# Reordering of the mixer tail: sample-state updates, output transposes, layer norm and output projection, with a new PSUM bank assignment

A Trainium2 kernel in raw Bass, reviewed for correctness before it was run.

## The reference

~~~python
import math
import jax, jax.numpy as jnp
from jax import lax
import numpy as np
D_MODEL = 1024
BATCH = 1
SEQ = 256
DEPTH = 2
DEC_BATCH = 8
DEC_SEQ = 4
PAST_LEN = 2048
PAGE_SIZE = 128
D_MIX = D_MODEL
W_A = D_MIX // 4
NH_A = 4
HD_A = W_A // NH_A
CONV_A = 4
LRU_C = 8.0
W_B = D_MIX // 4
CONV_B = 31
W_C = D_MIX // 2
NH_C = 8
HD_C = W_C // NH_C
RET_CHUNK = 128
ROPE_BASE = 10000.0
N_GROUPS = 4
EXPERTS_PER_GROUP = 8
N_EXPERTS = N_GROUPS * EXPERTS_PER_GROUP
TOP_K = 2
D_EXPERT = D_MODEL // 4
D_IN = 2 * W_A + 2 * W_B + 4 * W_C
EPS = 1e-6
kernel_name = "hymba_style_lru_conv_retention_hmoe_step"
def rmsnorm(x, g):
    xf = x.astype(jnp.float32)
    y = xf * lax.rsqrt(jnp.mean(xf * xf, axis=-1, keepdims=True) + EPS)
    return (y * g.astype(jnp.float32)).astype(x.dtype)
def layernorm_f32(x, g, b):
    mu = jnp.mean(x, axis=-1, keepdims=True)
    xc = x - mu
    var = jnp.mean(xc * xc, axis=-1, keepdims=True)
    return xc * lax.rsqrt(var + EPS) * g.astype(jnp.float32) + b.astype(jnp.float32)
def causal_dwconv(x, buf, w, b):
    xp = jnp.concatenate([buf.astype(x.dtype), x], axis=1)
    y = lax.conv_general_dilated(xp, w[:, None, :].astype(x.dtype), window_strides=(1,), padding='VALID',
                                 dimension_numbers=('NWC', 'WIO', 'NWC'), feature_group_count=x.shape[-1])
    return y + b.astype(x.dtype), xp[:, -(w.shape[0] - 1):]
def rglru(xc, h0, wa, ba, wx, bx, lam):
    B, T, W = xc.shape
    xf = xc.astype(jnp.float32)
    xh = xf.reshape(B, T, NH_A, HD_A)
    r = jax.nn.sigmoid(jnp.einsum('bthi,hij->bthj', xh, wa.astype(jnp.float32)).reshape(B, T, W) + ba.astype(jnp.float32))
    i = jax.nn.sigmoid(jnp.einsum('bthi,hij->bthj', xh, wx.astype(jnp.float32)).reshape(B, T, W) + bx.astype(jnp.float32))
    log_a = -LRU_C * r * jax.nn.softplus(-lam.astype(jnp.float32))
    a = jnp.exp(log_a)
    bterm = jnp.sqrt(-jnp.expm1(2.0 * log_a)) * (i * xf)
    bterm = bterm.at[:, 0].add(a[:, 0] * h0.astype(jnp.float32))
    def combine(c1, c2):
        a1, b1 = c1
        a2, b2 = c2
        return a1 * a2, a2 * b1 + b2
    _, h = lax.associative_scan(combine, (a, bterm), axis=1)
    return h, h[:, -1]
def rope(x, pos):
    half = x.shape[-1] // 2
    inv = ROPE_BASE ** (-jnp.arange(half, dtype=jnp.float32) / half)
    ang = pos.astype(jnp.float32)[:, None] * inv[None, :]
    cos = jnp.cos(ang)[None, :, None, :]
    sin = jnp.sin(ang)[None, :, None, :]
    x1, x2 = x[..., :half], x[..., half:]
    return jnp.concatenate([x1 * cos - x2 * sin, x1 * sin + x2 * cos], axis=-1)
def retention(q, k, v, S0, chunk):
    B, T, H, D = q.shape
    N = T // chunk
    log_g = jnp.log1p(-jnp.exp2(-5.0 - jnp.arange(H, dtype=jnp.float32)))
    idx = jnp.arange(chunk, dtype=jnp.float32)
    diff = idx[:, None] - idx[None, :]
    causal = diff >= 0
    dmat = jnp.where(causal[None], jnp.exp(jnp.where(causal, diff, 0.0)[None] * log_g[:, None, None]), 0.0)
    xi = jnp.exp((idx + 1.0)[None, :] * log_g[:, None])
    zeta = jnp.exp((chunk - 1.0 - idx)[None, :] * log_g[:, None])
    g_chunk = jnp.exp(chunk * log_g)
    def to_chunks(t):
        return t.reshape(B, N, chunk, H, D).transpose(1, 0, 3, 2, 4)
    def step(S, qkv):
        qc, kc, vc = qkv
        inner = jnp.einsum('bhid,bhjd->bhij', qc, kc) * dmat
        o = jnp.einsum('bhij,bhjd->bhid', inner, vc) + jnp.einsum('bhid,bhde->bhie', qc, S) * xi[None, :, :, None]
        S_new = g_chunk[None, :, None, None] * S + jnp.einsum('bhjd,bhje->bhde', kc * zeta[None, :, :, None], vc)
        return S_new, o
    S_last, o = lax.scan(step, S0.astype(jnp.float32), (to_chunks(q), to_chunks(k), to_chunks(v)))
    o = o.transpose(1, 0, 3, 2, 4).reshape(B, T, H, D)
    return o, S_last
def hier_moe(x, wg, bg, we, be, w1, w3, w2):
    B, T, D = x.shape
    xt = x.reshape(B * T, D)
    xf = xt.astype(jnp.float32)
    pg = jax.nn.softmax(xf @ wg.astype(jnp.float32) + bg.astype(jnp.float32), axis=-1)
    g_sel = jnp.argmax(pg, axis=-1)
    p_top = jnp.take_along_axis(pg, g_sel[:, None], axis=-1)
    le = (xf @ we.astype(jnp.float32) + be.astype(jnp.float32)).reshape(-1, N_GROUPS, EXPERTS_PER_GROUP)
    le_sel = jnp.take_along_axis(le, g_sel[:, None, None], axis=1)[:, 0]
    top_v, top_i = lax.top_k(le_sel, TOP_K)
    pe = jax.nn.softmax(top_v, axis=-1)
    eid = g_sel[:, None] * EXPERTS_PER_GROUP + top_i
    gates = jnp.sum(jax.nn.one_hot(eid, N_EXPERTS, dtype=jnp.float32) * (p_top * pe)[..., None], axis=1)
    def expert(acc, params):
        w1e, w3e, w2e, ge = params
        h = jax.nn.silu(xt @ w1e) * (xt @ w3e)
        return acc + ge[:, None] * (h @ w2e).astype(jnp.float32), None
    y, _ = lax.scan(expert, jnp.zeros((B * T, D), jnp.float32), (w1, w3, w2, gates.T))
    return y.astype(x.dtype).reshape(B, T, D)
def setup_inputs(seed: int = 0) -> dict:
    key = jax.random.key(seed)
    ks = jax.random.split(key, 40)
    nrm = lambda k, shape, s: jax.random.normal(k, shape, jnp.float32) * s
    a0 = jax.random.uniform(ks[14], (DEPTH, W_A), jnp.float32, 0.9, 0.999)
    return {
        "x_prompt": nrm(ks[0], (BATCH, SEQ, D_MODEL), 1.0),
        "x_sample": nrm(ks[1], (DEC_BATCH, DEC_SEQ, D_MODEL), 1.0),
        "state_lru_h": nrm(ks[2], (DEPTH, DEC_BATCH, W_A), 0.5),
        "state_lru_conv": nrm(ks[3], (DEPTH, DEC_BATCH, CONV_A - 1, W_A), 1.0),
        "state_conv": nrm(ks[4], (DEPTH, DEC_BATCH, CONV_B - 1, W_B), 0.5),
        "state_ret": nrm(ks[5], (DEPTH, DEC_BATCH, NH_C, HD_C, HD_C), 2.0),
        "norm_mix_g": 1.0 + nrm(ks[6], (DEPTH, D_MODEL), 0.01),
        "norm_ffn_g": 1.0 + nrm(ks[7], (DEPTH, D_MODEL), 0.01),
        "final_norm_g": 1.0 + nrm(ks[8], (D_MODEL,), 0.01),
        "w_in": nrm(ks[9], (DEPTH, D_MODEL, D_IN), D_MODEL ** -0.5),
        "lru_conv_w": nrm(ks[10], (DEPTH, CONV_A, W_A), CONV_A ** -0.5),
        "lru_conv_b": nrm(ks[11], (DEPTH, W_A), 0.02),
        "lru_wa": nrm(ks[12], (DEPTH, NH_A, HD_A, HD_A), HD_A ** -0.5),
        "lru_ba": nrm(ks[13], (DEPTH, W_A), 0.1),
        "lru_wx": nrm(ks[15], (DEPTH, NH_A, HD_A, HD_A), HD_A ** -0.5),
        "lru_bx": nrm(ks[16], (DEPTH, W_A), 0.1),
        "lru_lambda": jnp.log(a0) - jnp.log1p(-a0),
        "cm_dw_w": nrm(ks[17], (DEPTH, CONV_B, W_B), CONV_B ** -0.5),
        "cm_dw_b": nrm(ks[18], (DEPTH, W_B), 0.02),
        "cm_ln_g": 1.0 + nrm(ks[19], (DEPTH, W_B), 0.01),
        "cm_ln_b": nrm(ks[20], (DEPTH, W_B), 0.02),
        "ret_norm_g": 1.0 + nrm(ks[21], (DEPTH, W_C), 0.01),
        "w_out": nrm(ks[22], (DEPTH, D_MIX, D_MODEL), D_MIX ** -0.5),
        "moe_w_group": nrm(ks[23], (DEPTH, D_MODEL, N_GROUPS), D_MODEL ** -0.5),
        "moe_b_group": nrm(ks[24], (DEPTH, N_GROUPS), 0.01),
        "moe_w_expert": nrm(ks[25], (DEPTH, D_MODEL, N_EXPERTS), D_MODEL ** -0.5),
        "moe_b_expert": nrm(ks[26], (DEPTH, N_EXPERTS), 0.01),
        "moe_w1": nrm(ks[27], (DEPTH, N_EXPERTS, D_MODEL, D_EXPERT), D_MODEL ** -0.5),
        "moe_w3": nrm(ks[28], (DEPTH, N_EXPERTS, D_MODEL, D_EXPERT), D_MODEL ** -0.5),
        "moe_w2": nrm(ks[29], (DEPTH, N_EXPERTS, D_EXPERT, D_MODEL), D_EXPERT ** -0.5),
    }
def reference(x_prompt, x_sample, state_lru_h, state_lru_conv, state_conv, state_ret,
              norm_mix_g, norm_ffn_g, final_norm_g, w_in, lru_conv_w, lru_conv_b,
              lru_wa, lru_ba, lru_wx, lru_bx, lru_lambda, cm_dw_w, cm_dw_b, cm_ln_g, cm_ln_b,
              ret_norm_g, w_out, moe_w_group, moe_b_group, moe_w_expert, moe_b_expert,
              moe_w1, moe_w3, moe_w2):
    splits = [W_A, 2 * W_A, 2 * W_A + 2 * W_B, 2 * W_A + 2 * W_B + W_C,
              2 * W_A + 2 * W_B + 2 * W_C, 2 * W_A + 2 * W_B + 3 * W_C]
    def layer(x, h0, buf_a, buf_b, S0, pos, l):
        Bn, T, _ = x.shape
        u = rmsnorm(x, norm_mix_g[l])
        proj = u @ w_in[l]
        a_gate, a_x, b_in, c_q, c_k, c_v, c_g = jnp.split(proj, splits, axis=-1)
        xa, nbuf_a = causal_dwconv(a_x, buf_a, lru_conv_w[l], lru_conv_b[l])
        ha, h_last = rglru(xa, h0, lru_wa[l], lru_ba[l], lru_wx[l], lru_bx[l], lru_lambda[l])
        out_a = jax.nn.gelu(a_gate.astype(jnp.float32)) * ha
        glu = b_in[..., :W_B] * jax.nn.sigmoid(b_in[..., W_B:])
        cb, nbuf_b = causal_dwconv(glu, buf_b, cm_dw_w[l], cm_dw_b[l])
        out_b = jax.nn.silu(layernorm_f32(cb.astype(jnp.float32), cm_ln_g[l], cm_ln_b[l]))
        q = rope(c_q.reshape(Bn, T, NH_C, HD_C).astype(jnp.float32), pos)
        k = rope(c_k.reshape(Bn, T, NH_C, HD_C).astype(jnp.float32), pos) * (HD_C ** -0.5)
        v = c_v.reshape(Bn, T, NH_C, HD_C).astype(jnp.float32)
        o, S_last = retention(q, k, v, S0, math.gcd(T, RET_CHUNK))
        mu = jnp.mean(o, axis=-1, keepdims=True)
        oc = o - mu
        o = oc * lax.rsqrt(jnp.mean(oc * oc, axis=-1, keepdims=True) + EPS)
        o = o.reshape(Bn, T, W_C) * ret_norm_g[l].astype(jnp.float32)
        out_c = jax.nn.silu(c_g.astype(jnp.float32)) * o
        mix = jnp.concatenate([out_a, out_b, out_c], axis=-1).astype(x.dtype) @ w_out[l]
        x = x + mix
        x = x + hier_moe(rmsnorm(x, norm_ffn_g[l]), moe_w_group[l], moe_b_group[l], moe_w_expert[l],
                         moe_b_expert[l], moe_w1[l], moe_w3[l], moe_w2[l])
        return x, h_last, nbuf_a, nbuf_b, S_last
    Bp, Tp, _ = x_prompt.shape
    Bs, Ts, _ = x_sample.shape
    pos_p = jnp.arange(Tp, dtype=jnp.int32)
    pos_s = PAST_LEN + jnp.arange(Ts, dtype=jnp.int32)
    xp, xs = x_prompt, x_sample
    p_h, p_ca, p_cb, p_S = [], [], [], []
    s_h, s_ca, s_cb, s_S = [], [], [], []
    for l in range(DEPTH):
        xp, h, ca, cb, S = layer(xp, jnp.zeros((Bp, W_A), jnp.float32),
                                 jnp.zeros((Bp, CONV_A - 1, W_A), xp.dtype),
                                 jnp.zeros((Bp, CONV_B - 1, W_B), xp.dtype),
                                 jnp.zeros((Bp, NH_C, HD_C, HD_C), jnp.float32), pos_p, l)
        p_h.append(h); p_ca.append(ca); p_cb.append(cb); p_S.append(S)
        xs, h, ca, cb, S = layer(xs, state_lru_h[l], state_lru_conv[l], state_conv[l], state_ret[l], pos_s, l)
        s_h.append(h); s_ca.append(ca); s_cb.append(cb); s_S.append(S)
    y_prompt = rmsnorm(xp, final_norm_g)
    y_sample = rmsnorm(xs, final_norm_g)
    return (y_prompt, y_sample,
            jnp.stack(p_h), jnp.stack(p_ca), jnp.stack(p_cb), jnp.stack(p_S),
            jnp.stack(s_h), jnp.stack(s_ca), jnp.stack(s_cb), jnp.stack(s_S))
_drawn_inputs = setup_inputs
def setup_inputs(seed=0):
    import zlib
    import numpy as np
    out = dict(_drawn_inputs(seed))
    spreads = {}
    factors = {'final_norm_g': 200.0,
     'cm_ln_g': 49.094,
     'ret_norm_g': 41.504,
     'cm_ln_b': 23.281,
     'moe_b_group': 35.09,
     'moe_b_expert': 21.832,
     'norm_ffn_g': 7.857,
     'lru_ba': 2.811}
    for name, (base, spread) in spreads.items():
        noise = np.random.default_rng([zlib.crc32(name.encode()), seed]).standard_normal(out[name].shape)
        drawn = base * np.exp(spread * noise) if base else spread * noise
        out[name] = __import__('jax').numpy.asarray(drawn.astype(out[name].dtype))
    for name, factor in factors.items():
        out[name] = (out[name] * factor).astype(out[name].dtype)
    return out
~~~

## The kernel before

This version passed the check below.

Parts that the change does not touch are left out, as marked.

~~~python
from contextlib import ExitStack
import numpy as np
import concourse.bass as bass
from concourse import mybir
F32 = mybir.dt.float32
BF16 = mybir.dt.bfloat16
U32 = mybir.dt.uint32
I32 = mybir.dt.int32
ALU = mybir.AluOpType
ACT = mybir.ActivationFunctionType
AX = mybir.AxisListType.X
DEPTH, D, SEQ, NB, DT = 2, 1024, 256, 8, 4
NT = SEQ + NB * DT
TILES = [(0, 128), (128, 128), (256, 32)]
KT = D // 128
W_A = W_B = 256
CONV_A, CONV_B = 4, 31
NH, HD = 8, 64
NG, EPG = 4, 8
NE = NG * EPG
FE = 256
EPS = 1e-6
PAST = 2048
SLOTS = 64
OVER = 8
NBLK = NE + OVER
OUTSIDE = 2048
NPAIR = NE // 2
BIG = 1.0e30
LA, LS = 3 + SEQ, 3 + DT
LB, LT = 30 + SEQ, 30 + DT
SCAN = SEQ + NB * (DT + 1)
PARAMS = [("cw", CONV_A * 2), ("cb", 2), ("ba", 2), ("bx", 2), ("lam", 2), ("dw", CONV_B * 2),
          ("db", 2), ("lg", 2), ("lb", 2), ("rg", 4)]
PCOL, _n = {}, 0
for _name, _k in PARAMS:
    PCOL[_name] = _n
    _n += _k
NPRM = _n
CONSTS = [("ident", 128), ("upper", 128), ("dmat", 1024), ("dmats", 256), ("xi", 8), ("zeta", 8),
# ... lines 41 to 47 left out
NCONST = _n
def constants():
# ... lines 50 to 80 left out
    inv = (np.float32(10000.0) ** (-np.arange(half, dtype=np.float32) / np.float32(half))).astype(np.float32)
    pos = np.zeros((128, 3), np.float32)
    pos[:, 0], pos[:, 1] = p, p + 128
    pos[:32, 2] = PAST + s % DT
    ang = (pos[:, :, None] * inv[None, None, :]).astype(np.float32).astype(np.float64)
    put("cos", np.cos(ang))
    put("sin", np.sin(ang))
    e = np.arange(NE)
    put("iota", np.tile(np.arange(128), (128, 1)))
    put("first", np.tile(SLOTS * np.arange(NBLK), (128, 1)))
    put("ovc", np.tile(SLOTS * (NE - 1 - e), (128, 1)))
    put("thr", np.tile(SLOTS * (1 + np.arange(4)), (128, 1)))
    put("iotaj", np.tile(np.arange(OVER), (128, 1)))
    put("desc", np.tile(NG - np.arange(NG), (128, 1)))
    put("vals", (2 * (p[:, None, None] + 128 * np.arange(3)[None, :, None]) + np.arange(2) - OUTSIDE).reshape(128, 6))
    return c
def bank_plan():
    jobs = [("n1t0a", 0), ("n1t0b", 1), ("n1t1a", 2), ("n1t1b", 3), ("n1t2a", 0)]
    jobs += [(f"b{c}", 4 + c % 4) for c in range(4)] + [("sa", 1), ("sc", 2)]
    jobs += [(f"b{c}", 4 + c % 4) for c in range(4, 8)]
    jobs += [("q0", 0), ("k0", 1), ("s2", 2), ("gr0", 7), ("gi0", 3), ("gr1", 4), ("gi1", 5),
             ("tq0", 6), ("tk0", 7), ("q1", 0), ("tq2", 3), ("tk2", 4), ("st", 5), ("k1", 1),
             ("in0e", 5), ("in0o", 6), ("v0", 7), ("tq1", 3), ("S0", 4), ("tk1", 5), ("inse", 0), ("inso", 6),
             ("v1", 2), ("in1e", 1), ("in1o", 3), ("o0", 7), ("x1e", 4), ("x1o", 5), ("g0", 0), ("o1", 2),
             ("S1", 6), ("lnm", 4), ("xse", 1), ("xso", 3), ("os", 7), ("lnv", 2), ("g1", 5), ("ht", 6),
             ("to0", 0), ("to1", 1), ("su0", 3), ("su1", 4), ("su2", 6), ("su3", 7), ("to2", 2)]
    jobs += [("w00", 0), ("w01", 1), ("w10", 3), ("w11", 4), ("n2t0a", 5), ("n2t0b", 6), ("w2", 7),
             ("n2t1a", 2), ("n2t1b", 0), ("n2t2a", 1)]
    jobs += [("lgT", 3), ("lg", 2), ("cum", 5), ("tab", 6)]
    return jobs
PLACE = (1, 3, 2)
GROUPS = NE // 4
BANK, PER_BANK = {}, [0] * 8
for _name, _b in bank_plan():
    assert _name not in BANK
    BANK[_name] = (_b, PER_BANK[_b])
    PER_BANK[_b] += 1
EXPERT_BASE = list(PER_BANK)
EXPERT_TURN = [2, 2, 4, 4, 2, 2, 6, 4]
PER_BANK = [n + GROUPS * k for n, k in zip(PER_BANK, EXPERT_TURN)]
OUTS = [(SEQ, D), (NB * DT, D), (DEPTH, 1, W_A), (DEPTH, 1, CONV_A - 1, W_A), (DEPTH, 1, CONV_B - 1, W_B),
        (DEPTH, 1, NH, HD, HD), (DEPTH, NB, W_A), (DEPTH, NB, CONV_A - 1, W_A),
        (DEPTH, NB, CONV_B - 1, W_B), (DEPTH, NB, NH, HD, HD)]
class Own:
    def __init__(self, eng, sem):
        self.eng, self.sem, self.n = eng, sem, 0
    def __call__(self, ins):
        ins.then_inc(self.sem, 1)
        self.n += 1
        return self.n
    def wait(self, n=None):
        self.eng.wait_ge(self.sem, self.n if n is None else n)
def build(nc, ins, outs):
    (x_prompt, x_sample, st_lru_h, st_lru_conv, st_conv, st_ret, g_mix, g_ffn, g_fin, w_in, p_cw, p_cb,
     w_a, p_ba, w_x, p_bx, p_lam, p_dw, p_db, p_lg, p_lb, p_rg, w_out, w_grp, b_grp, w_exp, b_exp,
     w1, w3, w2, cst) = ins
    (y_prompt, y_sample, o_lru_h, o_lru_conv, o_conv, o_ret, s_lru_h, s_lru_conv, s_conv, s_ret) = outs
    params = [(p_cw, "cw"), (p_cb, "cb"), (p_ba, "ba"), (p_bx, "bx"), (p_lam, "lam"), (p_dw, "dw"),
              (p_db, "db"), (p_lg, "lg"), (p_lb, "lb"), (p_rg, "rg")]
    xn_dram = nc.dram_tensor("xn_scratch", (NT, D), F32, kind="Internal").ap()
    with ExitStack() as ctx:
        def sb(name, shape, dt=F32):
            return ctx.enter_context(nc.sbuf_tensor(name, shape, dt))
        def sem(name):
            return ctx.enter_context(nc.semaphore(name))
        ring = sb("ring", [128, 12, 2048])
        x = sb("x", [128, 3, D])
        uT = sb("uT", [128, KT * NT])
        mixT = sb("mixT", [128, KT, NT])
        rows = sb("rows", [128, 2, D])
        arena = sb("arena", [128, 4096])
        const = sb("const", [128, NCONST])
        qT = sb("qT", [128, 4, NT])
        kT = sb("kT", [128, 4, NT])
        kr = sb("kr", [128, 3, 512])
        v = sb("v", [128, 3, 512])
        sg = sb("sg", [128, 3, 512])
# ... lines 158 to 164 left out
        tt = sb("tt", [128, 2, 512])
        S1 = sb("S1", [128, 4, HD])
        bd = sb("bd", [128, 2, 2, 128])
        prm = sb("prm", [128, DEPTH, NPRM])
        wr = sb("wr", [128, KT, NG + NE])
        gmx = sb("gmx", [128, DEPTH, KT])
# ... lines 171 to 183 left out
        psum = ctx.enter_context(nc.psum_tensor("psum", [128, 8, 512], F32))
# ... lines 185 to 190 left out
        AG, XA = arena[:, 0:576], arena[:, 576:1152]
        RG, RI = arena[:, 1152:1728], arena[:, 1744:2320]
        IG = arena[:, 2320:2896]
        HS = arena[:, 1152:1744].rearrange("p (c n) -> p c n", c=2)
# ... lines 195 to 204 left out
        P = rows[:, :, :].rearrange("p c (q m i) -> p c q m i", q=2, m=4)
# ... lines 206 to 253 left out
        def ssa(a):
            return a[:, :, SEQ:SCAN].rearrange("p c (b t) -> p c b t", b=NB)
        def bc(a, shape):
            return a.to_broadcast(shape)
        bank_full = [sem(f"bank_full{b}") for b in range(8)]
# ... lines 259 to 286 left out
        O = [{n: sem(f"ov{l}_{n}") for n in ("w", "idx", "gath", "xT", "xTe", "h", "he", "hT", "th", "tm", "hTe",
# ... lines 288 to 333 left out
        def _(sp):
# ... lines 335 to 358 left out
            def expert2(l, it, u):
                e = 4 * it + u
                sp.dma_start(ring[:, 3 * u + 2, :].rearrange("p (f d) -> p f d", f=2),
                             w2[l, e].rearrange("(f p) d -> p f d", p=128)).then_inc(granule_in[3 * u + 2], 16)
            for l in range(DEPTH):
                for g in range(12):
# ... lines 365 to 397 left out
                for f in range(2):
                    sp.dma_start(spare_w2[f], w2[l, NE - 1, 128 * f:128 * f + 128, :]).then_inc(spare2_in, 16)
                for it in range(1, GROUPS):
                    for pair in range(2):
# ... lines 402 to 411 left out
                with sp.If(n > 0):
                    with sp.Fori(0, n) as j:
# ... lines 414 to 416 left out
                        sp.dma_start(ring[:, 2, :].rearrange("p (f d) -> p f d", f=2),
                                     w2[l, bass.ds(e, 1)].rearrange("o (f p) d -> p (o f) d", p=128)).then_inc(O[l]["w"], 16)
                        sp.wait_ge(O[l]["done"], j + 1)
                        sp.sem_inc(O[l]["seen"], 1)
# ... lines 421 to 430 left out
        def _(pe):
# ... lines 432 to 438 left out
            def transpose(out, in_, n):
                return pe.transpose(out, in_, ident[0:n, 0:n])
            def norm(l, s, t):
                n = TILES[t][1]
                pe.wait_ge(rows_ready, 6 * l + 3 * s + t + 1)
# ... lines 444 to 462 left out
            for l in range(DEPTH):
# ... lines 464 to 490 left out
                def project_samples():
# ... lines 492 to 494 left out
                    for k in range(KT):
                        for h in range(4):
                            w = ring[:, 4 + 2 * h:6 + 2 * h, :].rearrange("p g (k c) -> p g k c", k=KT)
                            i = pe.matmul(b[32 * h:32 * h + 32, :], uTk[:, k, SEQ:NT], w[:, :, k, :], start=k == 0, stop=k == KT - 1,
                                          skip_group_check=True)
                    done(i, "s2")
                def gates(name, which, c):
# ... lines 502 to 504 left out
                    b = start(l, name)
                    done(pe.matmul(b[:, 0:NT], bd[:, which, c, :], XA[:, NT * c:NT * c + NT], start=True, stop=True), name)
                def turn(name, t):
                    o, n = TILES[t]
                    src, s, k = (tt[:, 0, :], qr_ready, 3 * l + PLACE[t]) if name[1] == "q" else (kr[:, t, :], kr_ready, 3 * l + PLACE[t])
                    pe.wait_ge(s, k)
                    b = start(l, name)[:, 0:4 * n].rearrange("p (m t) -> p m t", m=4)
# ... lines 512 to 514 left out
                def inner(c):
                    o, n = TILES[c]
                    freed(pe, l, f"tk{c}")
                    nm = [f"in{c}e", f"in{c}o"] if c < 2 else ["inse", "inso"]
                    b = [start(l, z)[0:n, 0:4 * n].rearrange("p (m t) -> p m t", m=4) for z in nm]
                    for m in range(4):
                        for q in range(2):
                            h = slice(64 * q, 64 * q + 64)
                            i = pe.matmul(b[q][:, m, :], kT[h, m, o:o + n], qT[h, m, o:o + n], start=True, stop=True)
                            if m == 3:
                                done(i, nm[q])
                def state(c):
                    freed(pe, l, f"v{c}")
                    pe.wait_ge(kz_ready, 3 * l + PLACE[c])
                    b = start(l, f"S{c}")[:, 0:256].rearrange("p (m e) -> p m e", m=4)
                    for m in range(4):
                        for q in range(2):
                            h = 64 * (2 * m + q)
                            i = pe.matmul(b[64 * q:64 * q + 64, m, :], kr[:, c, h:h + 64], v[:, c, h:h + 64], start=True, stop=True,
                                          skip_group_check=True)
                    done(i, f"S{c}")
                def inside(c):
                    freed(pe, l, f"in{c}e")
                    freed(pe, l, f"in{c}o")
                    freed(pe, l, f"v{c}")
                    b = start(l, f"o{c}")
                    for m in range(4):
                        for q in range(2):
                            h = 64 * (2 * m + q)
                            i = pe.matmul(b[:, h:h + 64], P[:, c, q, m, :], v[:, c, h:h + 64], start=True, stop=True)
                    done(i, f"o{c}")
                def mean(name):
                    b = start(l, name)
                    for c in range(2):
                        i = pe.matmul(b[:, 0:NT], ones[:, :], cb[:, NT * c:NT * c + NT], start=c == 0, stop=c == 1)
                    done(i, name)
                def turn_out(t):
                    o, n = TILES[t]
                    pe.wait_ge(oc_ready, 3 * l + t + 1)
                    b = start(l, f"to{t}")[:, 0:4 * n].rearrange("p (m t) -> p m t", m=4)
                    for m in range(4):
                        i = transpose(b[:, m, :], sg[0:n, t, 128 * m:128 * m + 128], n)
                    done(i, f"to{t}")
                project("q0", 4, 0)
                project("k0", 6, 0)
                project_samples()
                gates("gr0", 0, 0)
                gates("gi0", 1, 0)
                gates("gr1", 0, 1)
                gates("gi1", 1, 1)
                turn("tq0", 0)
                turn("tk0", 0)
                project("q1", 4, 1)
                turn("tq2", 2)
                turn("tk2", 2)
                pe.wait_ge(stage_ready, l + 1)
                b = start(l, "st")
                for c in range(4):
                    i = transpose(b[0:64, 128 * c:128 * c + 128], stg[:, c, :], 128)
                done(i, "st")
                project("k1", 6, 1)
                inner(0)
                project("v0", 8, 0)
                turn("tq1", 1)
                state(0)
                turn("tk1", 1)
                inner(2)
                project("v1", 8, 1)
# ... lines 583 to 586 left out
                for m in range(4):
                    for q in range(2):
                        h = slice(64 * q, 64 * q + 64)
                        i = pe.matmul(b[q][:, m, :], qT[h, m, 128:256], S1[h, m, :], start=True, stop=True)
                        if m == 3:
                            done(i, ("x1e", "x1o")[q])
                project("g0", 10, 0)
                inside(1)
                state(1)
                pe.wait_ge(conv_ready, l + 1)
                mean("lnm")
                pe.wait_ge(s0_in, 128 * (l + 1))
                b = [start(l, z) for z in ("xse", "xso")]
                for m in range(4):
                    for q in range(2):
                        h = slice(64 * q, 64 * q + 64)
                        i = pe.matmul(b[q][32 * m:32 * m + 32, :], qT[h, m, SEQ:NT], S0[h, m, :, :], start=True, stop=True,
                                      skip_group_check=True)
                        if m == 3:
                            done(i, ("xse", "xso")[q])
                freed(pe, l, "inse")
                freed(pe, l, "inso")
                freed(pe, l, "s2")
                b = start(l, "os")[:, 0:128].rearrange("p (q e) -> p q e", q=2)
                for m in range(4):
                    for q in range(2):
                        h = 64 * (2 * m + q)
                        i = pe.matmul(b[32 * m:32 * m + 32, q, :], ps_[0:32, q, m, :], v[0:32, 2, h:h + 64], start=True, stop=True,
                                      skip_group_check=True)
                done(i, "os")
                pe.wait_ge(ln_sq, l + 1)
                mean("lnv")
                project("g1", 10, 1)
                pe.wait_ge(h_ready, l + 1)
                b = start(l, "ht")
                for c in range(2):
                    i = transpose(b[0:9, 128 * c:128 * c + 128], hst[:, c, :], 128)
                done(i, "ht")
                turn_out(0)
                turn_out(1)
                pe.wait_ge(kz_ready, 3 * l + PLACE[2])
                for m in range(4):
                    pe.wait_ge(vx_ready, 4 * l + m + 1)
                    b = start(l, f"su{m}")
                    for q in range(2):
                        h = 64 * (2 * m + q)
                        i = pe.matmul(b[64 * q:64 * q + 64, :], kr[0:32, 2, h:h + 64], Vx[:, m % 2, q, :, :], start=True, stop=True,
                                      skip_group_check=True)
                    done(i, f"su{m}")
                turn_out(2)
                pe.wait_ge(mixa_done, l + 1)
                pe.wait_ge(mixb_done, l + 1)
                for t in range(2):
                    freed(pe, l, f"to{t}")
                    for h in range(2):
                        for g in (8 + 2 * h, 9 + 2 * h):
                            granule(pe, l, g, "out")
                        w = ring[:, 8 + 2 * h:10 + 2 * h, :].rearrange("p g (k c) -> p g k c", k=KT)
                        b = start(l, f"w{t}{h}")
                        for k in range(KT):
                            i = pe.matmul(b, mixT[:, k, 128 * t:128 * t + 128], w[:, :, k, :], start=k == 0, stop=k == KT - 1)
                        done(i, f"w{t}{h}")
                norm(l, 1, 0)
                freed(pe, l, "to2")
                b = start(l, "w2")
                for k in range(KT):
                    for q in range(4):
                        w = ring[:, 8 + q, :].rearrange("p (k c) -> p k c", k=KT)
                        i = pe.matmul(b[32 * q:32 * q + 32, 0:256], mixT[:, k, SEQ:NT], w[:, k, :], start=k == 0,
                                      stop=k == KT - 1, skip_group_check=True)
                done(i, "w2")
                norm(l, 1, 1)
                def logits(o, n):
                    for k in range(KT):
                        i = pe.matmul(bank("lgT")[0:NG + NE, o:o + n], wr[:, k, :], uTk[:, k, o:o + n], start=k == 0, stop=k == KT - 1)
                    return i
                pe.wait_ge(wr_in, 32 * (l + 1))
                freed(pe, l, "n2t0b")
                start(l, "lgT")
                logits(0, 128)
                norm(l, 1, 2)
                freed(pe, l, "n2t2a")
                done(logits(128, NT - 128), "lgT")
                freed(pe, l, "lgT")
                b = start(l, "lg")[:, 0:3 * (NG + NE)].rearrange("p (t e) -> p t e", t=3)
                for t, (o, n) in enumerate(TILES):
                    i = transpose(b[0:n, t, :], lgT[:, o:o + n], NG + NE)
                done(i, "lg")
                pe.wait_ge(osum_ready, l + 1)
                b = start(l, "cum")[:, 0:128].rearrange("p (t e) -> p t e", t=4)
                for t in range(4):
                    for s in range(min(t, 2) + 1):
                        n = TILES[s][1]
                        i = pe.matmul(b[:, t, :], (upb if s == t else onesb)[0:n, :], osumb[0:n, s, :], start=s == 0,
                                      stop=s == min(t, 2))
                done(i, "cum")
                b = start(l, "tab")[:, 0:2 * NBLK]
                for t, (o, n) in enumerate(TILES):
                    pe.wait_ge(mark_ready, 3 * l + t + 1)
                    for k in range(2):
# ... lines 687 to 703 left out
                def up(u, it, spare=False):
# ... lines 705 to 714 left out
                    for k in range(KT):
                        for j in range(2):
                            i = pe.matmul(b[64 * j:64 * j + 64, 0:FE], xsT[:, u // 2, k, s], w[j][:, k, :], start=k == 0,
                                          stop=k == KT - 1, skip_group_check=True)
                    finish(i, "h", u)
                def turn_h(u, it):
# ... lines 721 to 822 left out
        def _(dve):
# ... lines 824 to 827 left out
            T = dve.tensor_tensor
            S = dve.tensor_scalar
            STT = dve.scalar_tensor_tensor
# ... lines 831 to 838 left out
            def parameters():
# ... lines 840 to 862 left out
                dve.wait_ge(prm_ready, 2)
            def scaled(l, s, t):
                n = TILES[t][1]
                dve.wait_ge(rms_ready, 6 * l + 3 * s + t + 1)
# ... lines 867 to 871 left out
                S(rows[0:n, t % 2, :], x[0:n, t, :], rec[0:n, t:t + 1], None, ALU.mult).then_inc(rows_ready, 1)
            def turned(l, s, t):
                g = (gmx, gff)[s]
                o, n = TILES[t]
# ... lines 876 to 880 left out
            for l in range(DEPTH):
# ... lines 882 to 975 left out
                def rotate_q(t, name="", lo=0):
                    if t:
                        full(dve, l, ("", "tq2", "tq0")[t])
                    rotate(name or f"q{t}", t, tt[0:TILES[t][1], 0, :], lo, "cos", "sin", TILES[t][1], qr_ready)
                    dve.wait_ge(qr_ready, 3 * l + PLACE[t])
                def rotate_k(t, name="", lo=0):
                    rotate(name or f"k{t}", t, kr[0:TILES[t][1], t, :], lo, "cos", "sin", TILES[t][1], kr_ready)
                    dve.wait_ge(kr_ready, 3 * l + PLACE[t])
                def gate_v(t):
                    n = TILES[t][1]
                    name = f"g{t}" if t < 2 else "s2"
# ... lines 987 to 989 left out
                def mask_scores(c):
                    for q in range(2):
# ... lines 992 to 998 left out
                        free(i, name)
                def group_norm(src, n, H, t, dst=None):
                    mu, va = st_mu[0:n, 0:H], st_va[0:n, 0:H]
                    sq = tt[0:n, 1, 0:H * HD].rearrange("p (h e) -> p h e", h=H)
# ... lines 1003 to 1009 left out
                    do(T(src if dst is None else dst, src, bc(va.unsqueeze(2), [n, H, HD]), ALU.mult))
                def gated(t, src):
                    n = TILES[t][1]
                    freed(dve, l, f"g{t}" if t < 2 else "s2")
# ... lines 1014 to 1042 left out
                dve.wait_ge(gelu_ready, l + 1)
                m0 = mixT[:, 0:2, :].rearrange("p c t -> p (c t)")
                do(STT(m0, m0, 1.0, AG, ALU.add, ALU.mult))
                own(STT(spr(mixT[:, 0:2, :]), spr(mixT[:, 0:2, :]), 0.5, spr(HS), ALU.mult, ALU.mult))
                for c in range(2):
                    ms = mixT[:, c, SEQ:NT].rearrange("p (b t) -> p b t", b=NB)
                    own(STT(ms, ms, 0.5, ssa(HS)[:, c, :, 1:5], ALU.mult, ALU.mult))
                own(dve.tensor_copy(hst[:, :, 0:1], HS[:, :, SEQ - 1:SEQ]))
# ... lines 1051 to 1053 left out
                own.wait()
                dve.sem_inc(mixa_done, 1)
                taps(12, 15)
                full(dve, l, "S0")
                if l:
                    dve.wait_ge(ret_out, 32 * l)
                free(dve.tensor_copy(S1[:, :, :], bank("S0")[:, 0:256].rearrange("p (m e) -> p m e", m=4)), "S0")
                mask_scores(2)
                taps(15, 24)
# ... lines 1063 to 1066 left out
                freed(dve, l, "o0")
                group_norm(tt[:, 0, :].rearrange("p (h e) -> p h e", h=NH), 128, NH, 0)
                taps(24, CONV_B)
                own.wait()
                dve.sem_inc(conv_ready, 1)
                gate_v(0)
                gated(0, tt[:, 0, :])
                t3 = tt[:, 0, :].rearrange("p (m q e) -> p m q e", m=4, q=2)
                for q in range(2):
# ... lines 1076 to 1078 left out
                    free(T(t3[:, :, q, :], bank(name)[:, 0:256].rearrange("p (m e) -> p m e", m=4),
                           bc(xi.unsqueeze(2), [128, 4, HD]), ALU.mult), name)
                    freed(dve, l, name)
                full(dve, l, "o1")
                free(T(tt[:, 0, :], tt[:, 0, :], bank("o1"), ALU.add), "o1")
                freed(dve, l, "o1")
                full(dve, l, "lnm")
                for c in range(2):
                    i = T(xc[:, NT * c:NT * c + NT], cb[:, NT * c:NT * c + NT], bank("lnm")[:, 0:NT], ALU.subtract)
                    free(i, "lnm") if c else own(i)
                group_norm(tt[:, 0, :].rearrange("p (h e) -> p h e", h=NH), 128, NH, 1, normed1.rearrange("p (h e) -> p h e", h=NH))
                do(T(S1[:, :, :], S1[:, :, :], bc(C("gch").unsqueeze(2), [128, 4, HD]), ALU.mult))
                full(dve, l, "S1")
                free(T(S1[:, :, :], S1[:, :, :], bank("S1")[:, 0:256].rearrange("p (m e) -> p m e", m=4), ALU.add), "S1")
                for q in range(2):
                    name = ("xse", "xso")[q]
                    full(dve, l, name)
                    free(T(tt[:, q, :].rearrange("p (b e) -> p b e", b=NB), bank(name).rearrange("p (b e) -> p b e", b=NB),
                           bc(C("cmask")[:, 8 * q:8 * q + 8].unsqueeze(2), [128, NB, HD]), ALU.mult), name)
                    freed(dve, l, name)
                for q in range(2):
                    own(dve.tensor_reduce(osm[:, q, :], tt[:, q, :].rearrange("p (b e) -> p e b", b=NB), AX, ALU.add))
                own.wait()
                full(dve, l, "os")
                free(T(osm[:, :, :], osm[:, :, :], bank("os")[:, 0:128].rearrange("p (q e) -> p q e", q=2), ALU.add), "os")
                freed(dve, l, "os")
                freed(dve, l, "lnv")
                do(dve.reciprocal(rs[:, :], rs[:, :]))
                do(T(xc[:, :].rearrange("p (c t) -> p c t", c=2), xc[:, :].rearrange("p (c t) -> p c t", c=2),
                     bc(rs[:, :].unsqueeze(1), [128, 2, NT]), ALU.mult))
                for c in range(2):
                    S(xc[:, NT * c:NT * c + NT], xc[:, NT * c:NT * c + NT], P_(l, "lg", c), P_(l, "lb", c), ALU.mult, ALU.add).then_inc(ln_arg, 1)
                group_norm(osm[:, :, :], 128, 2, 2)
                dve.sem_inc(os_norm, 1)
                gate_v(1)
                gated(1, normed1)
                def turned_out(t):
                    o, n = TILES[t]
                    name = f"to{t}"
                    full(dve, l, name)
                    free(T(mixT[:, 4:8, o:o + n], bank(name)[:, 0:4 * n].rearrange("p (m t) -> p m t", m=4),
                           bc(prm[:, l, PCOL["rg"]:PCOL["rg"] + 4].unsqueeze(2), [128, 4, n]), ALU.mult), name)
                turned_out(0)
                turned_out(1)
                dve.wait_ge(os_packed, l + 1)
                gated(2, tt[0:32, 0, :])
                dve.wait_ge(ln_tanh, l + 1)
                STT(mixT[:, 2:4, :].rearrange("p c t -> p (c t)"), cb[:, :], 1.0, xc[:, :], ALU.add, ALU.mult).then_inc(mixb_done, 1)
                for m in range(4):
                    name = f"su{m}"
                    full(dve, l, name)
                    s = S0[:, m, :, :].rearrange("p b e -> p (b e)")
                    free(STT(s, s, C("gst")[:, m:m + 1], bank(name), ALU.mult, ALU.add), name)
                turned_out(2)
                for t in range(2):
                    for h in range(2):
                        name = f"w{t}{h}"
                        full(dve, l, name)
                        s = x[:, t, 512 * h:512 * h + 512]
                        free(T(s, s, bank(name), ALU.add), name)
                    if t:
                        scaled(l, 1, 0)
                turned(l, 1, 0)
                scaled(l, 1, 1)
                full(dve, l, "w2")
                for q in range(4):
                    s = x[0:32, 2, 256 * q:256 * q + 256]
                    i = T(s, s, bank("w2")[32 * q:32 * q + 32, 0:256], ALU.add)
                    free(i, "w2") if q == 3 else own(i)
                turned(l, 1, 1)
                scaled(l, 1, 2)
                turned(l, 1, 2)
                full(dve, l, "lg")
                lg = bank("lg")[:, 0:3 * (NG + NE)].rearrange("p (t e) -> p t e", t=3)
                G = lg[:, :, 0:NG]
                do(dve.tensor_reduce(r_gm[:, :], G, AX, ALU.max))
                gm3 = bc(r_gm[:, :].unsqueeze(2), [128, 3, NG])
                T(r_ex[:, :, :], G, gm3, ALU.subtract).then_inc(lg_arg, 1)
                do(T(r_oh[:, :, :], G, gm3, ALU.is_equal))
                do(T(r_oh[:, :, :], r_oh[:, :, :], bc(C("desc").unsqueeze(1), [128, 3, NG]), ALU.mult))
                do(dve.tensor_reduce(r_gm[:, :], r_oh[:, :, :], AX, ALU.max))
                do(T(r_oh[:, :, :], r_oh[:, :, :], gm3, ALU.is_equal))
                E3 = lg[:, :, NG:].rearrange("p t (g e) -> p t g e", g=NG)
                M3 = masked.rearrange("p t (g e) -> p t g e", g=NG)
                do(S(r_oh[:, :, :], r_oh[:, :, :], -1.0, BIG, ALU.add, ALU.mult))
                free(T(M3, E3, bc(r_oh[:, :, :].unsqueeze(3), [128, 3, NG, EPG]), ALU.add), "lg")
                freed(dve, l, "lg")
                for t in range(3):
# ... lines 1167 to 1173 left out
                for k in range(2):
                    own(T(onehot[:, :, k, :], bc(C("iota")[:, 0:NE].unsqueeze(1), [128, 3, NE]), bc(r_if[:, :, k].unsqueeze(2), [128, 3, NE]), ALU.is_equal))
                own.wait()
                T(osumb[:, :, :], onehot[:, :, 0, :], onehot[:, :, 1, :], ALU.add).then_inc(osum_ready, 1)
# ... lines 1178 to 1188 left out
                own(dve.memset(ov[:, 3, :], 0.0))
                do(T(cmp_, bc(cum[:, 3, :].unsqueeze(2), [128, NE, 4]), bc(C("thr").unsqueeze(1), [128, NE, 4]), ALU.is_gt))
                do(dve.tensor_reduce(ov[:, 0, :], cmp_, AX, ALU.add))
                do(dve.tensor_tensor_scan(ov[:, 1, :], ov[:, 0, :], ov[:, 3, :], 0.0, ALU.add, ALU.add))
                do(T(ov[:, 2, :], ov[:, 1, :], ov[:, 0, :], ALU.subtract))
                do(STT(ov[:, 2, :], ov[:, 2, :], float(SLOTS), C("ovc"), ALU.mult, ALU.add))
                do(S(ge, cum[:, 0:3, :], float(SLOTS), None, ALU.is_ge))
                do(T(ge, ge, bc(ov[:, 2:3, :], [128, 3, NE]), ALU.mult))
                free(T(bsum, cum[:, 0:3, :], bc(C("first")[:, 0:NE].unsqueeze(1), [128, 3, NE]), ALU.add), "cum")
                freed(dve, l, "cum")
                do(T(bsum, bsum, ge, ALU.add))
# ... lines 1200 to 1206 left out
                do(T(slot_blk[:, :, :], slot[:, :, :], slot_in[:, :, :], ALU.subtract))
                for t, (o, n) in enumerate(TILES):
                    for k in range(2):
                        own(S(slot_oh[0:n, t, k, :].rearrange("p (i s) -> p i s", i=2), bc(C("iota", n)[:, 0:SLOTS].unsqueeze(1), [n, 2, SLOTS]),
                              slot_in[0:n, t, k:k + 1], None, ALU.is_equal))
                        for v_, what in enumerate((C("vals", n)[:, 2 * t + k:2 * t + k + 1], gate[0:n, t, k:k + 1])):
                            i = S(blk_oh[0:n, t, k, v_, :], C("first", n), slot_blk[0:n, t, k:k + 1], what, ALU.is_equal, ALU.mult)
                            if not (k and v_):
# ... lines 1215 to 1324 left out
        def _(act):
# ... lines 1326 to 1329 left out
            A = act.activation
            act.dma_start(gmx[:, :, :], g_mix.rearrange("l (p k) -> p l k", k=KT)).then_inc(g_in, 16)
            act.dma_start(gff[:, :, :], g_ffn.rearrange("l (p k) -> p l k", k=KT)).then_inc(g_in, 16)
            act.dma_start(lbias[0:NG, :], b_grp.rearrange("l g -> g l"), allow_slow_non_contiguous=True).then_inc(g_in, 16)
            act.dma_start(lbias[NG:, :], b_exp.rearrange("l g -> g l"), allow_slow_non_contiguous=True).then_inc(g_in, 16)
            def mean_square(t):
                n = TILES[t][1]
# ... lines 1337 to 1339 left out
            for l in range(DEPTH):
# ... lines 1341 to 1370 left out
                def gate(name, dst, bias, c):
                    full(act, l, name)
                    free(A(dst[:, NT * c:NT * c + NT], bank(name)[:, 0:NT], ACT.Tanh, bias=P_(l, bias, c), scale=0.5), name)
                def turned(name, t):
                    o, n = TILES[t]
                    dst = qT if name[1] == "q" else kT
# ... lines 1377 to 1434 left out
                def group_std(t):
                    H = NH if t < 2 else 2
# ... lines 1437 to 1455 left out
                for q in range(2):
                    act.dma_start(o_ret[l, 0].rearrange("(m q) d e -> q d m e", q=2)[q], S1[64 * q:64 * q + 64, :, :]).then_inc(ret_out, 16)
                act.wait_ge(os_norm, l + 1)
                for m in range(4):
                    i = A(tt[0:32, 0, 128 * m:128 * m + 128], osm[32 * m:32 * m + 32, :, :].rearrange("p q e -> p (q e)"), ACT.Copy)
# ... lines 1461 to 1465 left out
                if l + 1 < DEPTH:
                    act.wait_ge(mixb_done, l + 1)
                    full(act, l, "w00")
                    load_states(act, l + 1)
# ... lines 1470 to 1532 left out
        def _(pool):
            own = Own(pool, own_pool)
            pool.memset(bd[:, :, :, :], 0.0).then_inc(bd_zero, 1)
            T = pool.tensor_tensor
            for l in range(DEPTH):
# ... lines 1538 to 1555 left out
                for t in (0, 2, 1):
                    n = TILES[t][1]
                    full(pool, l, f"tk{t}")
                    k3 = kr[0:n, t, :].rearrange("p (h e) -> p h e", h=NH)
                    T(k3, k3, bc(C("zeta" if t < 2 else "zetas", n).unsqueeze(2), [n, NH, HD]), ALU.mult).then_inc(kz_ready, 1)
                full(pool, l, "o0")
                full(pool, l, "o1")
                vm = bc(C("vmask", 32).unsqueeze(2), [32, NB, HD])
                for m in range(4):
                    if m > 1:
                        full(pool, l, f"su{m - 2}")
                    for q in range(2):
                        h = 64 * (2 * m + q)
                        i = T(Vx[:, m % 2, q, :, :], bc(v[0:32, 2, h:h + 64].unsqueeze(1), [32, NB, HD]), vm, ALU.mult)
                        i.then_inc(vx_ready, 1) if q else own(i)
                pool.wait_ge(idx_ready, l + 1)
                for t in range(3):
# ... lines 1573 to 1607 left out
_INS = ["x_prompt", "x_sample", "state_lru_h", "state_lru_conv", "state_conv", "state_ret", "norm_mix_g",
# ... lines 1609 to 1611 left out
_OUTS = [(1, SEQ, D), (NB, DT, D)] + OUTS[2:]
def kernel(**inputs):
# ... lines 1614 to 1617 left out
    for name, a in [(n, np.ascontiguousarray(inputs[n])) for n in _INS] + [("constants", constants())]:
        arrays[f"in_{name}"] = a
        ins.append(nc.dram_tensor(f"in_{name}", a.shape, mybir.dt.from_np(a.dtype), kind="ExternalInput").ap())
    outs = [nc.dram_tensor(f"out_{i}", s, F32, kind="ExternalOutput").ap() for i, s in enumerate(_OUTS)]
# ... lines 1622 to 1625 left out
~~~

## The change

The change shortens the stretch between retention and MoE routing by filling PE waits. The four sample-state products are spread between other matmuls through `new_states(m)`. The output projection starts on mixT blocks 0, 1 and 4–7 before branch B is ready, and tile 0 is normalised while tile 1 is still being projected. DVE group-normalises the samples and gates tile 1 before the layer-norm scaling, and the bank plan is permuted to fit the new PE order.

~~~diff
--- before.py
+++ after.py
@@ -101,11 +101,11 @@
     jobs += [("q0", 0), ("k0", 1), ("s2", 2), ("gr0", 7), ("gi0", 3), ("gr1", 4), ("gi1", 5),
              ("tq0", 6), ("tk0", 7), ("q1", 0), ("tq2", 3), ("tk2", 4), ("st", 5), ("k1", 1),
              ("in0e", 5), ("in0o", 6), ("v0", 7), ("tq1", 3), ("S0", 4), ("tk1", 5), ("inse", 0), ("inso", 6),
              ("v1", 2), ("in1e", 1), ("in1o", 3), ("o0", 7), ("x1e", 4), ("x1o", 5), ("g0", 0), ("o1", 2),
-             ("S1", 6), ("lnm", 4), ("xse", 1), ("xso", 3), ("os", 7), ("lnv", 2), ("g1", 5), ("ht", 6),
-             ("to0", 0), ("to1", 1), ("su0", 3), ("su1", 4), ("su2", 6), ("su3", 7), ("to2", 2)]
-    jobs += [("w00", 0), ("w01", 1), ("w10", 3), ("w11", 4), ("n2t0a", 5), ("n2t0b", 6), ("w2", 7),
+             ("S1", 6), ("lnm", 7), ("xse", 1), ("xso", 3), ("os", 4), ("su0", 0), ("lnv", 2), ("g1", 5), ("ht", 6),
+             ("su1", 4), ("to0", 3), ("su2", 6), ("to1", 1)]
+    jobs += [("w00", 5), ("su3", 7), ("to2", 2), ("w01", 1), ("w10", 3), ("n2t0a", 0), ("n2t0b", 6), ("w11", 4), ("w2", 7),
              ("n2t1a", 2), ("n2t1b", 0), ("n2t2a", 1)]
     jobs += [("lgT", 3), ("lg", 2), ("cum", 5), ("tab", 6)]
     return jobs
 PLACE = (1, 3, 2)
@@ -554,8 +554,16 @@
                     b = start(l, f"to{t}")[:, 0:4 * n].rearrange("p (m t) -> p m t", m=4)
                     for m in range(4):
                         i = transpose(b[:, m, :], sg[0:n, t, 128 * m:128 * m + 128], n)
                     done(i, f"to{t}")
+                def new_states(m):
+                    pe.wait_ge(vx_ready, 4 * l + m + 1)
+                    b = start(l, f"su{m}")
+                    for q in range(2):
+                        h = 64 * (2 * m + q)
+                        i = pe.matmul(b[64 * q:64 * q + 64, :], kr[0:32, 2, h:h + 64], Vx[:, m % 2, q, :, :], start=True, stop=True,
+                                      skip_group_check=True)
+                    done(i, f"su{m}")
                 project("q0", 4, 0)
                 project("k0", 6, 0)
                 project_samples()
                 gates("gr0", 0, 0)
@@ -613,41 +621,40 @@
                         h = 64 * (2 * m + q)
                         i = pe.matmul(b[32 * m:32 * m + 32, q, :], ps_[0:32, q, m, :], v[0:32, 2, h:h + 64], start=True, stop=True,
                                       skip_group_check=True)
                 done(i, "os")
+                pe.wait_ge(kz_ready, 3 * l + PLACE[2])
+                new_states(0)
                 pe.wait_ge(ln_sq, l + 1)
                 mean("lnv")
                 project("g1", 10, 1)
                 pe.wait_ge(h_ready, l + 1)
                 b = start(l, "ht")
                 for c in range(2):
                     i = transpose(b[0:9, 128 * c:128 * c + 128], hst[:, c, :], 128)
                 done(i, "ht")
+                new_states(1)
                 turn_out(0)
+                new_states(2)
                 turn_out(1)
-                pe.wait_ge(kz_ready, 3 * l + PLACE[2])
-                for m in range(4):
-                    pe.wait_ge(vx_ready, 4 * l + m + 1)
-                    b = start(l, f"su{m}")
-                    for q in range(2):
-                        h = 64 * (2 * m + q)
-                        i = pe.matmul(b[64 * q:64 * q + 64, :], kr[0:32, 2, h:h + 64], Vx[:, m % 2, q, :, :], start=True, stop=True,
-                                      skip_group_check=True)
-                    done(i, f"su{m}")
-                turn_out(2)
                 pe.wait_ge(mixa_done, l + 1)
-                pe.wait_ge(mixb_done, l + 1)
                 for t in range(2):
                     freed(pe, l, f"to{t}")
                     for h in range(2):
+                        if (t, h) == (0, 1):
+                            new_states(3)
+                            turn_out(2)
+                        if (t, h) == (1, 1):
+                            norm(l, 1, 0)
                         for g in (8 + 2 * h, 9 + 2 * h):
                             granule(pe, l, g, "out")
                         w = ring[:, 8 + 2 * h:10 + 2 * h, :].rearrange("p g (k c) -> p g k c", k=KT)
                         b = start(l, f"w{t}{h}")
-                        for k in range(KT):
-                            i = pe.matmul(b, mixT[:, k, 128 * t:128 * t + 128], w[:, :, k, :], start=k == 0, stop=k == KT - 1)
+                        for n_, k in enumerate((0, 1, 4, 5, 6, 7, 2, 3)):
+                            if (t, h, k) == (0, 0, 2):
+                                pe.wait_ge(mixb_done, l + 1)
+                            i = pe.matmul(b, mixT[:, k, 128 * t:128 * t + 128], w[:, :, k, :], start=n_ == 0, stop=n_ == KT - 1)
                         done(i, f"w{t}{h}")
-                norm(l, 1, 0)
                 freed(pe, l, "to2")
                 b = start(l, "w2")
                 for k in range(KT):
                     for q in range(4):
@@ -1101,25 +1108,25 @@
                 own.wait()
                 full(dve, l, "os")
                 free(T(osm[:, :, :], osm[:, :, :], bank("os")[:, 0:128].rearrange("p (q e) -> p q e", q=2), ALU.add), "os")
                 freed(dve, l, "os")
+                def turned_out(t):
+                    o, n = TILES[t]
+                    name = f"to{t}"
+                    full(dve, l, name)
+                    free(T(mixT[:, 4:8, o:o + n], bank(name)[:, 0:4 * n].rearrange("p (m t) -> p m t", m=4),
+                           bc(prm[:, l, PCOL["rg"]:PCOL["rg"] + 4].unsqueeze(2), [128, 4, n]), ALU.mult), name)
+                group_norm(osm[:, :, :], 128, 2, 2)
+                dve.sem_inc(os_norm, 1)
+                gate_v(1)
+                gated(1, normed1)
+                turned_out(0)
                 freed(dve, l, "lnv")
                 do(dve.reciprocal(rs[:, :], rs[:, :]))
                 do(T(xc[:, :].rearrange("p (c t) -> p c t", c=2), xc[:, :].rearrange("p (c t) -> p c t", c=2),
                      bc(rs[:, :].unsqueeze(1), [128, 2, NT]), ALU.mult))
                 for c in range(2):
                     S(xc[:, NT * c:NT * c + NT], xc[:, NT * c:NT * c + NT], P_(l, "lg", c), P_(l, "lb", c), ALU.mult, ALU.add).then_inc(ln_arg, 1)
-                group_norm(osm[:, :, :], 128, 2, 2)
-                dve.sem_inc(os_norm, 1)
-                gate_v(1)
-                gated(1, normed1)
-                def turned_out(t):
-                    o, n = TILES[t]
-                    name = f"to{t}"
-                    full(dve, l, name)
-                    free(T(mixT[:, 4:8, o:o + n], bank(name)[:, 0:4 * n].rearrange("p (m t) -> p m t", m=4),
-                           bc(prm[:, l, PCOL["rg"]:PCOL["rg"] + 4].unsqueeze(2), [128, 4, n]), ALU.mult), name)
-                turned_out(0)
                 turned_out(1)
                 dve.wait_ge(os_packed, l + 1)
                 gated(2, tt[0:32, 0, :])
                 dve.wait_ge(ln_tanh, l + 1)
@@ -1135,11 +1142,12 @@
                         name = f"w{t}{h}"
                         full(dve, l, name)
                         s = x[:, t, 512 * h:512 * h + 512]
                         free(T(s, s, bank(name), ALU.add), name)
-                    if t:
-                        scaled(l, 1, 0)
-                turned(l, 1, 0)
+                        if (t, h) == (0, 1):
+                            scaled(l, 1, 0)
+                        if (t, h) == (1, 0):
+                            turned(l, 1, 0)
                 scaled(l, 1, 1)
                 full(dve, l, "w2")
                 for q in range(4):
                     s = x[0:32, 2, 256 * q:256 * q + 256]
~~~

## The check

The check is the build for the chip, then a run in the instruction-level simulator with its race detector on. The run must end, and the outputs must be finite and agree with the reference within bounds. The ways it can end:

A. it passes
B. a data race: two accesses to the same memory (SBUF, PSUM or DRAM) that nothing orders, a PSUM bank conflict among them
C. a semaphore race: a wait that different increments can meet, or an increment or clear that is not ordered with a wait and can change what the wait sees
D. deadlock or hang: instructions wait on each other for ever, whether the build finds the cycle, the simulator stops, or the run times out
E. NaN or inf turns up in an output or on the way
F. wrong values: finite, but they differ from the reference by more than the check allows
G. a read of memory that was never written or still holds another tile's data, or an access out of bounds
H. the build refuses the kernel: no space, an operand or instruction that the hardware rules do not allow, or a check of the builder such as low-precision accumulation
I. the chip stops the program with an error

## The review, before the run

**Bank order.** Each job's rank in its bank comes from its place in `bank_plan()`, so PE must start the jobs of one bank in list order. The tails in the new PE order are:
- bank 0: g0, su0, n2t0a, n2t1b
- bank 1: xse, to1, w01, n2t2a
- bank 2: o1, lnv, to2, n2t1a, lg
- bank 3: xso, to0, w10, lgT
- bank 4: x1e, os, su1, w11
- bank 5: x1o, g1, w00, cum
- bank 6: S1, ht, su2, n2t0b, tab
- bank 7: o0, lnm, su3, w2

All eight match the plan. Counts stay 9, 9, 9, 9, 9, 10, 10, 9, so `EXPERT_BASE` and the per-layer totals do not move. The Trainium skill's PSUM page says two engines in one bank and quadrant collide; each reuse here is still gated by the previous job's free.

**Cycles between PE and DVE.**
- su0 needs g0 freed; `gate_v(0)` follows `conv_ready` directly.
- lnm needs o0 freed, which DVE awaits before `conv_ready`.
- os needs x1e, and su1 needs os. Both are freed before `group_norm(osm...)`.
- `turned_out(0)` needs to0. PE reaches it after lnv, g1, ht and su1, none of which needs anything later on DVE.
- w00 needs `mixb_done`. DVE's path there uses to0, to1, ACT's packing and tanh, but not su3 or to2, which PE now issues after w00.
- DVE then waits for su3 and to2 before adding w00. PE issues both without needing that add: bank 7 waits only for lnm and bank 2 only for lnv.
- `norm(l, 1, 0)` before w11 needs `scaled(l, 1, 0)`, now placed after w01. Its banks 0 and 6 need su0 and su2, already freed. DVE reaches `turned(l, 1, 0)` after w10 and before w11, which matches PE.

**Pool.** Vx has two halves. Writes for m=2 and m=3 wait for `full(pool, l, f"su{m - 2}")`, and su0 and su1 precede su2 and su3 on PE. `vx_ready` is awaited as 4l+m+1. `kz_ready` at 3l+2 means tiles 0 and 2, since Pool goes 0, 2, 1.

**mixT.** w00 reads blocks 0 and 1 after `mixa_done`, and 4–7 after `freed(pe, l, "to0")`. It reads 2 and 3 after the wait at k=2, which precedes k=3. Start and stop use `n_`, so the group opens and closes once. `turned_out(1)` writes concurrent with w00, and `turned_out(2)` writes concurrent with w01, hit other columns. The old code let `turned_out(2)` overlap w00.

**rows and tt.** `scaled(l, 1, 0)` writes rows half 0 only after DVE has seen o1 and every su job full. That covers P, and Vx too if it shares rows. `oc_ready` still counts tiles 0, 1, 2. ACT's write of `tt[0:32, 0, ...]` keeps its place between `os_norm` and `os_packed`. The `tt[:, 1]` scratch is used after `own.wait()`.

**Unshown ACT order.** In the old DVE order `freed(dve, l, "lnv")` preceded group norm 2, so ACT must take lnv before the third deviation. That is still feasible. A cycle would need ACT to wait on `ln_arg` before the third deviation or before g1's tanh. The natural place for the layer-norm tanh is after both. su2 now makes to1 depend on ht being freed. ACT can do that because `ln_arg` is sent before `turned_out(1)`.

**Least trusted place.** `full(act, l, "w00")` before `load_states(act, l + 1)` used to imply that su3 and to2 were finished, and it no longer does. If the loads land in kr, v, Vx or `sg[:, 2]`, that is a race. The preceding `mixb_done` wait suggests a target such as cb, xc or tt, which DVE has finished with by then. SP waits standing in for other work carry the same smaller risk.

**Numerics and shapes.** Only the K summation order changes. Output slices are the same; no new PSUM region is read unwritten.

Chances: A 74%, B 10%, C 2%, D 9%, E 1%, F 2%, G 1%, H 1%, I 0%.

Forecast: A

## The result

The version passed the check.

## Which parts matter

Each of these was run through the same check:

- the change without its part at lines 625 to 638 (from `turn_out(0)`) of the kernel before: failed with a data race ("RaceCondition: Single-core race (core 0) / READ(rows) without proper synchronization with prior op WRITE(rows) which is Pool instruction #23, but this READ is only synchronized with Pool instructions through #20. / Prior Instruction I-5587 :  PL TensorTensor wait:S[bank_full0]>=7 out=[dt.float32@rows_set:[[2048, 32], [1, 512]]] in=[dt.float32@v_set+1280:[[1536, 32], [0, 8], [1, 64]], dt.float32@const_set+1584:[[2006, 32], [1, 8], [0, 64]]] op=AluOpType.mult  update:S[own_pool]++1")
- the change without its part at lines 642 to 649 (from `for g in (8 + 2 * h, 9 + 2 * h):`) of the kernel before: read memory that it had not written, or went out of bounds ("RuntimeError: Attempt to read data for sbuf tensor mixT (id: 9) accessed memory that's uninitialized")

## Why

The version passed. Two runs with a part left out show that some of its pieces must move together.

**Sample-state products and Vx.** Pool writes `Vx[:, m % 2, ...]` and, for m above 1, first waits `full(pool, l, f"su{m - 2}")`. PE reads after `pe.wait_ge(vx_ready, 4 * l + m + 1)`. This handshake does not cover a second issue of su0 or su1 in the same layer.

The run without lines 625 to 638 keeps `new_states(0)` but restores the old loop over m, so su0 is issued twice (and, later in the program, su3 and to2 as well). It fails with a race on `rows`, and the printed write identifies itself:
- Its input offset `v_set+1280` is 2·512 + 256, which is tile 2 with h = 256, so m = 2 and q = 0.
- It waits on `bank_full0` at 7. Bank 0 in layer 0 holds n1t0a, n1t2a, q0, q1, inse, g0, su0, so 7 is the first su0.
- It writes `rows` at offset 0, which shows that Vx lies in `rows`.

After the first su0, Pool may therefore overwrite half 0. The unnamed READ is covered through Pool #20. If Pool's Vx products are numbered consecutively, #23 being m=2, q=0 makes #20 the second product of m=0. That fits the repeated su0, though the message does not name it.

**Start of the projection.** The change deletes the `mixb_done` wait that preceded all of w00 and puts it inside, at `if (t, h, k) == (0, 0, 2)`. Order (0, 1, 4, 5, 6, 7, 2, 3) keeps both branch-B blocks behind it. Blocks 0 and 1 are covered by `mixa_done`, and blocks 4–7 by `freed(pe, l, f"to{t}")`.

The run without lines 642 to 649 loses the inner wait while the outer one stays deleted; it also no longer issues su3 and to2. It reads `mixT` uninitialised. This fits blocks 2 and 3 in layer 0, before DVE's `STT(mixT[:, 2:4, :]...)`; the message names no block. Putting 3 before 2 in the tuple would leave block 3 unguarded in w00 (not run).

**Bank ranks.** `BANK` takes each rank from list order, and PE starts the jobs of every bank in that order. The per-bank counts stay 9, 9, 9, 9, 9, 10, 10, 9. Swapping two jobs of one bank on one side only would make waits refer to the wrong job (not run).

**`rows` against the second norm.** `scaled(l, 1, 0)` now follows the w01 add. DVE has already passed the full wait of all four su jobs, so no Vx reader remains. P overlaps `rows` as well. Pool waits for `full(pool, l, "o0")` and `full(pool, l, "o1")` before the first Vx write.

**PE and DVE do not wait in a ring.** DVE reaches `mixb_done` without su3, to2 or w00. PE issues su3 and to2 between w00 and w01, before DVE must consume w00. PE's `norm(l, 1, 0)` stands between w10 and w11, while DVE scales after w01 and turns after w10.

**Not settled.** No run isolates the bank permutation, the DVE reorder, the early norm or the earlier w00. Both failed runs are half-reverted edits: they show that the pieces depend on one another, not that each guard is minimal. ACT's `load_states` targets and several SP waits are left out above; the race-free pass is the only evidence for them.

## On a chip

The pass shows that the semaphore edges sufficed in the simulator; it does not show how the new overlap of PE, DVE and ACT over eight full banks behaves at chip timing. By the Trainium skill's PSUM page, two engines in one bank and quadrant at once raise an error and can give wrong data, so a chip run rests on the same full and freed waits. Whether the reorder saves time is shown by nothing above.

## The review in hindsight

The forecast was right. What decided it was matching the PE start order against `bank_plan()` bank by bank, then following DVE to `mixb_done` and finding that it needs neither su3 nor to2. The remark that the wait at k=2 "precedes k=3" names the guard whose absence fits the uninitialised read of `mixT`. The Vx handshake was also traced, and the conditional "Vx too if it shares rows" is confirmed by the race message, which writes `rows`.

There is one real gap. The early `scaled(l, 1, 0)` was checked against `rows` and the PE order, but its own visible wait, `dve.wait_ge(rms_ready, 6 * l + 3 * s + t + 1)`, was not discussed. Its likely producer, ACT's `mean_square`, is mostly left out, so that step rested on ACT's order being unchanged. The place given least trust, `full(act, l, "w00")` before `load_states`, was tested by no run of its own; the pass closes it only for the simulator.

## What to carry to other kernels

When work is hoisted out of a loop, check that the old issue is gone: a second issue of the same job can read a double buffer that the first completion already released, which fits the race on `rows`. When a wait is moved from before a loop to inside it, list which iterations read the guarded data and confirm that all of them come after the wait in the new order. Where bank ranks come from a list, compare the new issue order with that list bank by bank.
